# A change to a kernel

A Trainium2 kernel in Tile for eight cores. Each change is traced through the code before it is run; then its result is given, and at the end why.

## The inputs

From the reference program:

~~~python
D_MODEL = 2048
BATCH = 1
SEQ = 512
DEPTH = 1
CHUNK = 64
Q_BLOCK = 128
HEAD_DIM = 128
N_FOX_HEADS = D_MODEL // (2 * HEAD_DIM)
N_RET_HEADS = D_MODEL // (2 * HEAD_DIM)
D_FOX = N_FOX_HEADS * HEAD_DIM
D_RET = N_RET_HEADS * HEAD_DIM
D_MIX = D_FOX + D_RET
D_IN = 3 * D_FOX + N_FOX_HEADS + 4 * D_RET
N_GROUPS = 4
EXPERTS_PER_GROUP = 8
N_EXPERTS = N_GROUPS * EXPERTS_PER_GROUP
TOP_K = 2
D_EXPERT = D_MODEL // 4
MOE_BLOCK = 128
ROPE_BASE = 10000.0
EPS = 1e-6
FORGET_BIAS_INIT = 3.0
kernel_name = "hybrid_fox_retention_hmoe_adaln"
_drawn_inputs = setup_float32
def setup_float32(seed: int = 0) -> dict:
    key = jax.random.key(0)
    ks = jax.random.split(key, 20)
    L, D = DEPTH, D_MODEL
    nrm = jax.random.normal
    return {
        "x": nrm(ks[0], (BATCH, SEQ, D), jnp.float32),
        "c": nrm(ks[1], (BATCH, D), jnp.float32),
        "w_ada": nrm(ks[2], (L, D, 6 * D), jnp.float32) * D ** -0.5,
        "b_ada": 0.02 * nrm(ks[3], (L, 6 * D), jnp.float32),
        "norm1_w": 1.0 + 0.01 * nrm(ks[4], (L, D), jnp.float32),
        "w_in": nrm(ks[5], (L, D, D_IN), jnp.float32) * D ** -0.5,
        "forget_bias": FORGET_BIAS_INIT + 0.1 * nrm(ks[6], (L, N_FOX_HEADS), jnp.float32),
        "q_norm_w": 1.0 + 0.01 * nrm(ks[7], (L, HEAD_DIM), jnp.float32),
        "k_norm_w": 1.0 + 0.01 * nrm(ks[8], (L, HEAD_DIM), jnp.float32),
        "ret_norm_w": 1.0 + 0.01 * nrm(ks[9], (L, D_RET), jnp.float32),
        "w_out": nrm(ks[10], (L, D_MIX, D), jnp.float32) * D_MIX ** -0.5,
        "norm2_w": 1.0 + 0.01 * nrm(ks[11], (L, D), jnp.float32),
        "w_coarse": nrm(ks[12], (L, D, N_GROUPS), jnp.float32) * D ** -0.5,
        "b_coarse": 0.01 * nrm(ks[13], (L, N_GROUPS), jnp.float32),
        "w_fine": nrm(ks[14], (L, N_GROUPS, D, EXPERTS_PER_GROUP), jnp.float32) * D ** -0.5,
        "b_fine": 0.01 * nrm(ks[15], (L, N_GROUPS, EXPERTS_PER_GROUP), jnp.float32),
        "w1": nrm(ks[16], (L, N_EXPERTS, D, D_EXPERT), jnp.float32) * D ** -0.5,
        "w3": nrm(ks[17], (L, N_EXPERTS, D, D_EXPERT), jnp.float32) * D ** -0.5,
        "w2": nrm(ks[18], (L, N_EXPERTS, D_EXPERT, D), jnp.float32) * D_EXPERT ** -0.5,
    }
def setup_float32(seed=0):
    import zlib
    import numpy as np
    out = dict(_drawn_inputs(seed))
    spreads = {}
    factors = {'norm1_w': 4.779,
     'forget_bias': 2.883,
     'q_norm_w': 5.334,
     'k_norm_w': 4.419,
     'ret_norm_w': 3.284,
     'norm2_w': 2.886,
     'b_coarse': 3.705,
     'b_fine': 6.961}
    for name, (base, spread) in spreads.items():
        noise = np.random.default_rng([zlib.crc32(name.encode()), seed]).standard_normal(out[name].shape)
        drawn = base * np.exp(spread * noise) if base else spread * noise
        out[name] = __import__('jax').numpy.asarray(drawn.astype(out[name].dtype))
    for name, factor in factors.items():
        out[name] = (out[name] * factor).astype(out[name].dtype)
    return out
def setup_inputs():
    return {k: jnp.asarray(v).astype(jnp.bfloat16) for k, v in setup_float32(0).items()}
~~~

## The kernel

This version passes the check below.

~~~python
import numpy as np
import ml_dtypes
from contextlib import ExitStack
import concourse.bass as bass
import concourse.tile as tile
from concourse import mybir
from concourse.kernels.custom_comms.mesh import tile_mesh_allgather_device, tile_mesh_alltoall_device
F32 = mybir.dt.float32
BF = mybir.dt.bfloat16
F16 = mybir.dt.float16
AF = mybir.ActivationFunctionType
OP = mybir.AluOpType
AX = mybir.AxisListType
EPS = 1e-6
NEG = -1.0e30
GROUPS = [list(range(8))]
def input_shard_spec():
    return {}
def _consts():
    p = np.arange(128)
    c = {}
    k = np.arange(512)
    c["identb"] = np.eye(128, dtype=ml_dtypes.bfloat16)
    sel = np.zeros((12, 512), np.float32)
    for i in range(12):
        sel[i, (i % 4) * 128:(i % 4 + 1) * 128] = 1.0
    c["pack"] = np.concatenate([
        np.where(p[None, :] > p[:, None], NEG, 0.0),
        (p[:, None] < p[None, :]).astype(np.float32),
        np.broadcast_to(np.arange(1, 257, dtype=np.float32)[None, :], (128, 256)),
        -(p[:, None] <= p[None, :]).astype(np.float32)], 1).astype(ml_dtypes.bfloat16)
    c["selk"] = sel.astype(ml_dtypes.bfloat16)
    pos = np.arange(512, dtype=np.float32)
    theta = (np.float32(10000.0) ** (-np.arange(64, dtype=np.float32) / np.float32(64))).astype(np.float32)
    ang = (pos[:, None] * theta[None, :]).astype(np.float32)
    cs = np.stack([np.cos(ang), np.sin(ang)], 1).astype(np.float32)
    c["cs"] = cs.reshape(4, 128, 2, 64).transpose(1, 0, 2, 3).copy()
    lg = np.log(1.0 - 2.0 ** (-5.0 - np.arange(8)))
    d = k[None, :] - p[:, None]
    dt = np.where(d >= 0, np.exp(lg[:, None, None] * np.maximum(d, 0)) * 128.0 ** -0.5, 0.0)
    c["dt"] = dt.astype(np.float32)
    return c
def kernel(tc, ins, outs):
    nc = tc.nc
    out = outs[0]
    V, S, G, T, SY = nc.vector, nc.scalar, nc.gpsimd, nc.tensor, nc.sync
    PE = mybir.EngineType.PE
    pid = nc.partition_id()
    ds = bass.ds
    C = _consts()
    dc = {n: nc.inline_tensor(a, name="k_" + n) for n, a in C.items()}
    K = 1024
    es = ExitStack()
    with es:
        both = {mybir.EngineType.DVE, mybir.EngineType.Activation}
        keep = es.enter_context(tc.tile_pool(name="keep", bufs=1))
        big = es.enter_context(tc.tile_pool(name="big", bufs=1))
        tmp = es.enter_context(tc.tile_pool(name="tmp", bufs=2))
        ps = es.enter_context(tc.tile_pool(name="ps", bufs=8, space=bass.MemoryType.PSUM))
        es.enter_context(tc.manual_schedule(engines={PE, mybir.EngineType.SP}))
        def PS(shape, dt=F32):
            return ps.tile(shape, dt, name="psb", tag="b")
        def A(name, shape, dt, off):
            return big.tile(shape, dt, name=name, bufs=1, offset=int(off * K))
        def KP(name, shape, dt=F32):
            return keep.tile(shape, dt, name=name)
        def T2(name, shape, dt=F32):
            return tmp.tile(shape, dt, name=name, tag="t2", bufs=4)
        def T1(name, shape, dt=F16):
            return tmp.tile(shape, dt, name=name, tag="t1", bufs=6)
        epsc = KP("epsc", [128, 1])
        V.memset(epsc[:], EPS)
        def rsqrt(o, i, n):
            S.activation(o, i, AF.Ln, scale=1.0 / n, bias=epsc[:])
            S.activation(o, o, AF.Exp, scale=-0.5)
        stream = []
        def load(o, i, depth=3):
            d = SY.dma_start(o, i)
            if depth is None:
                return
            if len(stream) >= depth:
                tc.add_manual_dep(d.ins, stream[-depth].ins.name,
                                  mybir.DependencyInfo(mybir.DependencyClass.Sync, mybir.DependencyReason.DATA),
                                  reason="bounded number of loads in flight")
            stream.append(d)
        S.preload_act_table_set("natural_log_exp_and_others")
        vt = KP("vt", [128, 128], BF)
        ct = KP("ct", [128, 16], BF)
        ident = KP("ident", [128, 128], BF)
        fb = KP("fb", [128, 1], BF)
        qkr = KP("qkr", [128, 3, 128], BF)
        ba = ins["b_ada"][0].rearrange("(j c) -> j c", j=6)[:, ds(pid * 256, 256)]
        SY.dma_start(ident[:], dc["identb"][:, :])
        S.dma_start(ct[:], ins["c"][0].rearrange("(p k) -> p k", p=128))
        S.dma_start(vt[0:16, :], ins["norm1_w"][0].rearrange("(k p) -> k p", p=128))
        S.dma_start(vt[32:44, :], ba.rearrange("j (h p) -> j h p", p=128))
        S.dma_start(vt[16:32, :], ins["norm2_w"][0].rearrange("(k p) -> k p", p=128))
        wa_src = ins["w_ada"][0].rearrange("(p k) c -> p k c", k=16)
        wa = {}
        def load_ada(j, off, depth=3):
            wa[j] = A("wa%d" % j, [128, 16, 256], BF, off)
            for q in range(2):
                load(wa[j][:, q * 8:q * 8 + 8, :], wa_src[:, q * 8:q * 8 + 8, ds(pid * 256 + j * 2048, 256)], depth)
        xn = A("xn", [128, 4, 2048], BF, 0)
        x_src = ins["x"][0].rearrange("(t p) d -> p t d", p=128)
        load_ada(1, 96, 3)
        load_ada(0, 104, 3)
        for t in range(4):
            load(xn[:, t, :], x_src[:, t, :])
        win = [A("win%d" % i, [128, 16, 128], BF, 64 + 4 * i) for i in range(7)]
        wf = KP("wf", [128, 16, 8], BF)
        pack = KP("pack", [128, 640], BF)
        selk = KP("selk", [12, 512], BF)
        maskn, tri, iota, ntri = pack[:, 0:128], pack[:, 128:256], pack[:, 256:512], pack[:, 512:640]
        cst = A("cst", [128, 4, 2, 64], F32, 136)
        dtab = A("dtab", [128, 512], F32, 140)
        win_src = ins["w_in"][0].rearrange("(k p) c -> p k c", p=128)
        segs = dict(qa=0, ka=1024, va=2048, qb=3080, kb=4104, vb=5128, gb=6152)
        order = ["qa", "ka", "va", "qb", "kb", "gb", "vb"]
        for i, sname in enumerate(order):
            load(win[i][:], win_src[:, :, ds(pid * 128 + segs[sname], 128)])
            if i == 1:
                load(wf[:], win_src[:, :, 3072:3080], None)
                load(pack[:], dc["pack"][:, :], None)
                load(selk[:], dc["selk"][:, :], None)
                load(fb[:], ins["forget_bias"][0][ds(pid, 1)].partition_broadcast(128), None)
                load(qkr[:, 2, :], ins["ret_norm_w"][0][ds(pid * 128, 128)].partition_broadcast(128), None)
            if i == 0:
                load(qkr[:, 0, :], ins["q_norm_w"][0].partition_broadcast(128), None)
                load(qkr[:, 1, :], ins["k_norm_w"][0].partition_broadcast(128), None)
            if i == 3:
                load(cst[:], dc["cs"][:, :, :, :], None)
            if i == 4:
                load(dtab[:], dc["dt"][:, :, :][ds(pid, 1)].rearrange("o p q -> (o p) q"), None)
        wrb = KP("wrb", [128, 2, 36], BF)
        brow = KP("brow", [128, 36], BF)
        load_ada(4, 48)
        load(wrb[:, :, 0:4], ins["w_coarse"][0][ds(pid * 256, 256), :].rearrange("(h p) e -> p h e", p=128), None)
        load_ada(3, 56)
        for h in range(2):
            load(wrb[:, h, 4:36].rearrange("p (g e) -> p g e", g=4),
                 ins["w_fine"][0][:, ds(pid * 256 + h * 128, 128), :].rearrange("g p e -> p g e"), None)
        load(brow[:, 0:4], ins["b_coarse"][0].partition_broadcast(128), None)
        load(brow[:, 4:36], ins["b_fine"][0].rearrange("g e -> (g e)").partition_broadcast(128), None)
        load_ada(2, 112)
        load_ada(5, 120)
        wout = A("wout", [128, 16, 256], BF, 128)
        wo_src = ins["w_out"][0].rearrange("(k p) c -> p k c", p=128)
        for q in range(2):
            load(wout[:, q * 8:q * 8 + 8, :], wo_src[:, q * 8:q * 8 + 8, ds(pid * 256, 256)])
        wz = KP("wz", [128, 512], BF)
        V.memset(wz[:], 0.0)
        ones = KP("ones", [128, 128], BF)
        V.memset(ones[:], 1.0)
        nonef = KP("nonef", [128, 128])
        V.memset(nonef[:], -1.0)
        onef = KP("onef", [128, 1])
        V.memset(onef[:], 1.0)
        wts = []
        SLOT = [96, 16, 0, 64, 48, 80, 32]
        for e in range(4):
            for nm in ("w1", "w3", "w2"):
                i = len(wts)
                rows = 16 if nm != "w2" else 4
                cols = 512 if nm != "w2" else 2048
                wts.append(A("x%d" % i, [128, rows, cols], BF, SLOT[i % 7]))
        def load_w(i):
            e, nm = i // 3, ("w1", "w3", "w2")[i % 3]
            w = wts[i]
            src = ins[nm][0][ds(pid * 4 + e, 1)].rearrange("o (k p) f -> p (o k) f", p=128)
            for q in range(4):
                if nm == "w2":
                    load(w[:, :, q * 512:(q + 1) * 512], src[:, :, q * 512:(q + 1) * 512])
                else:
                    load(w[:, q * 4:(q + 1) * 4, :], src[:, q * 4:(q + 1) * 4, :])
        def warm(n):
            wp = PS([128, 512])
            for _ in range(n):
                T.matmul(wp[:], wz[:, 0:128], wz[:], start=True, stop=True)
        pv = PS([128, 64], BF)
        T.transpose(pv[:, 0:44], vt[0:44, :], ident[0:44, 0:44])
        vec = KP("vec", [128, 64])
        V.tensor_copy(vec[:, 0:44], pv[:, 0:44])
        ce = KP("ce", [128, 16])
        S.activation(ce[:], ct[:], AF.Exp, scale=-1.0)
        V.tensor_scalar(ce[:], ce[:], 1.0, None, OP.add)
        V.reciprocal(ce[:], ce[:])
        V.tensor_tensor(ce[:], ce[:], ct[:], OP.mult)
        chl = KP("chl", [128, 16, 2], BF)
        V.tensor_copy(chl[:, :, 0], ce[:])
        V.tensor_tensor(chl[:, :, 1], ce[:], chl[:, :, 0], OP.subtract)
        i16 = KP("i16", [128, 128], F16)
        V.tensor_copy(i16[:], ident[:])
        identf = KP("identf", [128, 128])
        V.tensor_copy(identf[:], ident[:])
        mods = KP("mods", [128, 6, 2])
        m2 = KP("m2", [128, 6, 2])
        def ada(js):
            pm = PS([128, 6, 2, 2])
            for a, j in enumerate(js):
                for h in range(2):
                    for k in range(16):
                        T.matmul(pm[:, a, h, :], wa[j][:, k, h * 128:(h + 1) * 128], chl[:, k, :],
                                 start=(k == 0), stop=(k == 15))
            for a, j in enumerate(js):
                V.tensor_reduce(m2[:, j, :], pm[:, a, :, :], AX.X, OP.add)
                V.tensor_tensor(mods[:, j, :], m2[:, j, :], vec[:, 32 + 2 * j:34 + 2 * j], OP.add)
        ada([1, 0])
        ev1 = KP("ev1", [128, 8, 4])
        snd1 = KP("snd1", [128, 4])
        V.tensor_copy(snd1[:], mods[:, 0:2, :].rearrange("p j h -> p (j h)"))
        tile_mesh_allgather_device(tc, ev1[:], snd1[:], "R p f -> S p R f", replica_groups=GROUPS, stream="1")
        a1 = KP("a1", [128, 8, 2])
        ssq = KP("ssq", [128, 8])
        rstd = KP("rstd", [128, 4])
        junk = A("junk", [128, 2, 2048], BF, 144)
        xh = A("xh", [128, 4, 2048], F16, 16)
        h1 = A("h1", [128, 16, 512], F16, 32)
        xo = A("xo", [128, 4, 256], BF, 160)
        xoT = KP("xoT", [128, 2, 512], BF)
        warm(8)
        xm = ExitStack()
        xm.enter_context(tc.manual_schedule(engines=both))
        for t in range(5):
            if t < 4:
                S.activation(junk[:, 0, 0:1280], xn[:, t, 0:1280], AF.Square, accum_out=ssq[:, t:t + 1])
                V.tensor_tensor_reduce(junk[:, 1, 0:768], xn[:, t, 1280:2048], xn[:, t, 1280:2048], 1.0, 0.0,
                                       OP.mult, OP.add, ssq[:, 4 + t:5 + t])
            if t > 0:
                V.tensor_scalar(xh[:, t - 1, :], xn[:, t - 1, :], rstd[:, t - 1:t], None, OP.mult)
            if t < 4:
                V.tensor_tensor(ssq[:, t:t + 1], ssq[:, t:t + 1], ssq[:, 4 + t:5 + t], OP.add)
                rsqrt(rstd[:, t:t + 1], ssq[:, t:t + 1], 2048.0)
        V.scalar_tensor_tensor(a1[:], ev1[:, :, 2:4], 1.0, vec[:, 0:16].rearrange("p (r h) -> p r h", h=2), OP.add, OP.mult)
        for t in range(4):
            G.tensor_copy(xo[:, t, :], xn[:, t, ds(pid * 256, 256)])
        for hf in range(2):
            for kk in range(8):
                px = PS([128, 2, 256], F16)
                for k in range(2):
                    for t in range(2):
                        c0 = (kk * 2 + k) * 128
                        T.transpose(px[:, k, t * 128:(t + 1) * 128], xh[:, hf * 2 + t, c0:c0 + 128], i16[:])
                for k2 in range(2):
                    k = kk * 2 + k2
                    sc, sh = a1[:, k // 2, k % 2:k % 2 + 1], ev1[:, k // 2, k % 2:k % 2 + 1]
                    o = h1[:, k, hf * 256:hf * 256 + 256]
                    if kk in (1, 4, 6):
                        S.activation(o, px[:, k2, :], AF.Identity, scale=sc, bias=sh)
                    else:
                        V.tensor_scalar(o, px[:, k2, :], sc, sh, OP.mult, OP.add)
            if hf == 0:
                warm(4)
        xm.close()
        va = KP("va", [128, 4, 128], F16)
        vb = KP("vb", [128, 4, 128], F16)
        wsg = KP("wsg", [128, 4, 128])
        qT = KP("qT", [128, 512], F16)
        kT = KP("kT", [128, 512], F16)
        qbT = KP("qbT", [128, 512], F16)
        kbT = KP("kbT", [128, 512], F16)
        wrow = KP("wrow", [128, 128])
        def seg(w, n=128):
            z = PS([128, 4, n])
            for t in range(4):
                for k in range(16):
                    T.matmul(z[:, t, :], h1[:, k, t * 128:(t + 1) * 128], w[:, k, 0:n], start=(k == 0), stop=(k == 15))
            return z
        def flip(nat, dst):
            pt = PS([128, 512], F16)
            for t in range(4):
                T.transpose(pt[:, t * 128:(t + 1) * 128], nat[:, t, :], i16[:])
            S.copy(dst, pt[:])
        def ssum(z, sname):
            sq = T2("sq_" + sname, [128, 4, 128])
            S.activation(sq[:], z[:], AF.Square)
            ss = tmp.tile([128, 4], F32, name="ss")
            V.tensor_reduce(ss[:], sq[:], AX.X, OP.add)
            rsqrt(ss[:], ss[:], 128.0)
            return ss
        def rope(z):
            co = cst[:, :, 0, :].unsqueeze(2).to_broadcast([128, 4, 2, 64])
            si = cst[:, :, 1, :].unsqueeze(2).to_broadcast([128, 4, 2, 64])
            zz = z[:].rearrange("p t (h c) -> p t h c", h=2)
            r1 = T2("r1", [128, 4, 2, 64])
            r2 = T2("r2", [128, 4, 2, 64])
            V.tensor_tensor(r1[:], zz, co, OP.mult)
            V.tensor_tensor(r2[:], zz, si, OP.mult)
            nat = T1("natr", [128, 4, 128])
            V.tensor_tensor(nat[:, :, 0:64], r1[:, :, 0, :], r2[:, :, 1, :], OP.subtract)
            V.tensor_tensor(nat[:, :, 64:128], r1[:, :, 1, :], r2[:, :, 0, :], OP.add)
            return nat
        zq = seg(win[0])
        sq_ = ssum(zq, "q")
        V.scalar_tensor_tensor(wrow[:], qkr[:, 0, :], 128.0 ** -0.5, qkr[:, 1, :], OP.mult, OP.mult)
        qn = T1("qn", [128, 4, 128])
        for t in range(4):
            V.scalar_tensor_tensor(qn[:, t, :], zq[:, t, :], sq_[:, t:t + 1], wrow[:], OP.mult, OP.mult)
        for h in range(2):
            px = PS([128, 512], BF)
            for t in range(4):
                T.transpose(px[:, t * 128:(t + 1) * 128], xo[:, t, h * 128:(h + 1) * 128], ident[:])
            S.copy(xoT[:, h, :], px[:])
        zk = seg(win[1])
        sk_ = ssum(zk, "k")
        kn = T1("kn", [128, 4, 128])
        V.tensor_tensor(kn[:], zk[:], sk_[:].unsqueeze(2).to_broadcast([128, 4, 128]), OP.mult)
        zf = seg(wf, 8)
        ntrf = KP("ntrf", [128, 128])
        V.tensor_copy(ntrf[:], ntri)
        fbf = KP("fbf", [128, 1])
        V.tensor_copy(fbf[:], fb[:])
        fz = KP("fz", [128, 4])
        V.tensor_scalar(fz[:], zf[:, :, ds(pid, 1)].rearrange("p t o -> p (t o)"), fbf[:], None, OP.add)
        na = KP("na", [128, 4])
        V.scalar_tensor_tensor(na[:], fz[:], -1.0, fz[:], OP.mult, OP.min)
        S.activation(na[:], na[:], AF.Exp)
        S.activation(na[:], na[:], AF.Ln, bias=1.0)
        lf = KP("lf", [128, 4])
        V.scalar_tensor_tensor(lf[:], fz[:], 0.0, na[:], OP.min, OP.subtract)
        flip(qn, qT[:])
        zv = seg(win[2])
        S.copy(va[:], zv[:])
        flip(kn, kT[:])
        pc = PS([128, 4])
        T.matmul(pc[:], ntrf[:], lf[:], start=True, stop=False, skip_group_check=True)
        for d in range(1, 4):
            T.matmul(pc[:, d:4], nonef[:], lf[:, 0:4 - d], start=False, stop=(d == 3), skip_group_check=True)
        n3 = KP("n3", [128, 3, 4], BF)
        cr = KP("cr", [128, 4])
        V.tensor_copy(cr[:], pc[:])
        V.tensor_copy(n3[:, 0, :], cr[:])
        V.tensor_tensor(cr[:], cr[:], n3[:, 0, :], OP.subtract)
        V.tensor_copy(n3[:, 1, :], cr[:])
        V.tensor_tensor(cr[:], cr[:], n3[:, 1, :], OP.subtract)
        V.tensor_copy(n3[:, 2, :], cr[:])
        pcT = PS([12, 128], BF)
        T.transpose(pcT[:], n3[:].rearrange("p a b -> p (a b)"), ident[:])
        cT = KP("cT", [12, 128], BF)
        V.tensor_copy(cT[:], pcT[:])
        mineF = KP("mineF", [128, 512], F16)
        mineR = KP("mineR", [128, 512], F16)
        phs = []
        def fox_scores(t):
            n = (t + 1) * 128
            sp = PS([128, 512])
            T.matmul(sp[:, 0:n], qT[:, t * 128:n], kT[:, 0:n], start=True, stop=False, skip_group_check=True)
            T.matmul(sp[:, t * 128:n], ident[:], maskn, start=False, stop=False, skip_group_check=True)
            for k in range(t + 1):
                T.matmul(sp[:, k * 128:(k + 1) * 128], selk[:, k * 128:(k + 1) * 128], cT[:],
                         start=False, stop=(k == t), skip_group_check=True)
            mx = tmp.tile([128, 1], F32, name="mx", bufs=4)
            V.tensor_reduce(mx[:], sp[:, 0:n], AX.X, OP.max, negate=True)
            ph = T1("ph", [128, 512])
            l = tmp.tile([128, 1], F32, name="l", bufs=4)
            S.activation(ph[:, 0:n], sp[:, 0:n], AF.Exp, bias=mx[:], accum_out=l[:])
            V.reciprocal(l[:], l[:])
            V.tensor_scalar(ph[:, 0:n], ph[:, 0:n], l[:], None, OP.mult)
            phs.append(ph)
        pts = {}
        def fox_T(t):
            pp = PS([128, 4, 128], F16)
            for k in range(t + 1):
                T.transpose(pp[:, k, :], phs[t][:, k * 128:(k + 1) * 128], i16[:])
            pts[t] = T1("pTt", [128, 4, 128])
            S.copy(pts[t][:, 0:t + 1, :], pp[:, 0:t + 1, :])
        def fox_PV(t):
            po = PS([128, 128])
            for k in range(t + 1):
                T.matmul(po[:], va[:, k, :], pts[t][:, k, :], start=(k == 0), stop=(k == t))
            V.tensor_copy(mineF[:, t * 128:(t + 1) * 128], po[:])
        zqb = seg(win[3])
        for t in range(4):
            fox_scores(t)
        zkb = seg(win[4])
        qbn = rope(zqb)
        for t in range(4):
            fox_T(t)
        for t in range(4):
            fox_PV(t)
        evF = A("evF", [128, 8, 512], F16, 144)
        tile_mesh_allgather_device(tc, evF[:], mineF[:], "R p f -> S p R f", replica_groups=GROUPS, stream="F")
        kbn = rope(zkb)
        flip(qbn, qbT[:])
        zg = seg(win[5])
        eg = T2("eg", [128, 4, 128])
        V.tensor_scalar(eg[:], zg[:], -1.0, 40.0, OP.mult, OP.min)
        S.activation(eg[:], eg[:], AF.Exp)
        S.activation(eg[:], eg[:], AF.Ln, bias=1.0)
        S.activation(eg[:], eg[:], AF.Exp, scale=-1.0)
        V.tensor_tensor(wsg[:], zg[:], eg[:], OP.mult)
        V.tensor_tensor(wsg[:], wsg[:], qkr[:, 2, :].unsqueeze(1).to_broadcast([128, 4, 128]), OP.mult)
        flip(kbn, kbT[:])
        PTr = A("PTr", [128, 4, 512], F16, 160)
        for k in range(4):
            st = PS([128, 512])
            n = 512 - 128 * k
            T.matmul(st[:, 0:n], kbT[:, k * 128:(k + 1) * 128], qbT[:, k * 128:512], start=True, stop=True)
            V.tensor_tensor(PTr[:, k, k * 128:512], st[:, 0:n], dtab[:, 0:n], OP.mult)
        zvb = seg(win[6])
        S.copy(vb[:], zvb[:])
        po = PS([128, 4, 128])
        for t in range(4):
            for k in range(t + 1):
                T.matmul(po[:, t, :], PTr[:, k, t * 128:(t + 1) * 128], vb[:, k, :], start=(k == 0), stop=(k == t))
        so_ = ssum(po, "o")
        ob = T1("ob", [128, 4, 128])
        for t in range(4):
            V.scalar_tensor_tensor(ob[:, t, :], po[:, t, :], so_[:, t:t + 1], wsg[:, t, :], OP.mult, OP.mult)
        ada([4, 3])
        flip(ob, mineR[:])
        evR = A("evR", [128, 8, 512], F16, 152)
        tile_mesh_allgather_device(tc, evR[:], mineR[:], "R p f -> S p R f", replica_groups=GROUPS, stream="R")
        pms = [PS([128, 512]) for _ in range(2)]
        ada([2, 5])
        for h in range(2):
            for r in range(8):
                T.matmul(pms[h][:], wout[:, r, h * 128:(h + 1) * 128], evF[:, r, :], start=(r == 0), stop=False)
        a2o = KP("a2o", [128, 2])
        V.scalar_tensor_tensor(a2o[:], mods[:, 4, :], 1.0, vec[:, ds(pid * 2 + 16, 2)], OP.add, OP.mult)
        wrp = KP("wrp", [128, 2, 36])
        wrf = KP("wrf", [128, 2, 36])
        sh2b = T2("sh2b", [128, 2, 128])
        for h in range(2):
            V.tensor_scalar(wrp[:, h, :], wrb[:, h, :], a2o[:, h:h + 1], None, OP.mult)
            V.tensor_copy(wrf[:, h, :], wrb[:, h, :])
            V.tensor_copy(sh2b[:, h, :], mods[:, 3, h:h + 1].to_broadcast([128, 128]))
        pg = PS([128, 36])
        for h in range(2):
            T.matmul(pg[:], sh2b[:, h, :], wrf[:, h, :], start=(h == 0), stop=(h == 1))
        snd3 = KP("snd3", [128, 190])
        V.tensor_copy(snd3[:, 148:154], mods[:, 3:6, :].rearrange("p j h -> p (j h)"))
        V.tensor_copy(snd3[:, 154:190], pg[:, 0:36])
        warm(2)
        for i in range(7):
            load_w(i)
        x1T = A("x1T", [128, 2, 512], F32, 136)
        sqT = A("sqT", [128, 2, 512], BF, 140)
        x1b = A("x1b", [128, 2, 512], BF, 160)
        x1s = A("x1s", [128, 4, 256], BF, 162)
        for h in range(2):
            for r in range(8):
                T.matmul(pms[h][:], wout[:, 8 + r, h * 128:(h + 1) * 128], evR[:, r, :], start=False, stop=(r == 7))
            V.scalar_tensor_tensor(x1T[:, h, :], pms[h][:], mods[:, 2, h:h + 1], xoT[:, h, :], OP.mult, OP.add)
            S.activation(sqT[:, h, :], x1T[:, h, :], AF.Square)
            V.tensor_copy(x1b[:, h, :], x1T[:, h, :])
        pl = PS([128, 4, 37])
        for h in range(2):
            for t in range(4):
                T.matmul(pl[:, t, 0:36], x1T[:, h, t * 128:(t + 1) * 128], wrp[:, h, :],
                         start=(h == 0 and t == 0), stop=(h == 1), skip_group_check=True)
        for h in range(2):
            for t in range(4):
                T.matmul(pl[:, t, 36:37], sqT[:, h, t * 128:(t + 1) * 128], ones[:, 0:1],
                         start=False, stop=(h == 1), skip_group_check=True)
        V.tensor_copy(snd3[:, 0:148], pl[:].rearrange("p a b -> p (a b)"))
        ev3 = A("ev3", [128, 8, 190], F32, 144)
        tile_mesh_allgather_device(tc, ev3[:], snd3[:], "R p f -> S p R f", replica_groups=GROUPS, stream="3")
        pxb = PS([128, 4, 256], BF)
        for t in range(4):
            for h in range(2):
                T.transpose(pxb[:, t, h * 128:(h + 1) * 128], x1b[:, h, t * 128:(t + 1) * 128], ident[:])
        S.copy(x1s[:], pxb[:])
        xall = A("xall", [128, 8, 1024], BF, 112)
        tile_mesh_allgather_device(tc, xall[:], x1s[:].rearrange("p t c -> p (t c)"), "R p f -> S p R f", replica_groups=GROUPS, stream="x")
        dyn = [PS([128, 4, 128]) for _ in range(6)]
        for d in dyn:
            V.memset(d[:], 0.0)
        dyn_i = [0]
        def DB():
            dyn_i[0] += 1
            return dyn[dyn_i[0] % 6]
        es.enter_context(tc.manual_schedule(engines=both))
        lsum = KP("lsum", [128, 148])
        V.tensor_reduce(lsum[:], ev3[:, :, 0:148].rearrange("p r f -> p f r"), AX.X, OP.add)
        bias = KP("bias", [128, 36])
        V.tensor_reduce(bias[:], ev3[:, :, 154:190].rearrange("p r f -> p f r"), AX.X, OP.add)
        V.tensor_tensor(bias[:], bias[:], brow[:], OP.add)
        ev2 = KP("ev2", [128, 8, 6])
        V.tensor_copy(ev2[:], ev3[:, :, 148:154])
        g2c = KP("g2c", [128, 8, 2])
        V.tensor_copy(g2c[:], ev2[:, :, 4:6])
        a2 = KP("a2", [128, 8, 2])
        V.scalar_tensor_tensor(a2[:], ev2[:, :, 2:4], 1.0, vec[:, 16:32].rearrange("p (r h) -> p r h", h=2), OP.add, OP.mult)
        l4 = lsum[:].rearrange("p (t f) -> p t f", t=4)
        rs2 = KP("rs2", [128, 4])
        rsqrt(rs2[:], l4[:, :, 36], 2048.0)
        lg = KP("lg", [128, 4, 36])
        for t in range(4):
            V.scalar_tensor_tensor(lg[:, t, :], l4[:, t, 0:36], rs2[:, t:t + 1], bias[:], OP.mult, OP.add)
        cm = KP("cm", [128, 4])
        V.tensor_reduce(cm[:], lg[:, :, 0:4], AX.X, OP.max)
        dcx = KP("dcx", [128, 4, 4])
        V.tensor_tensor(dcx[:], lg[:, :, 0:4], cm[:].unsqueeze(2).to_broadcast([128, 4, 4]), OP.subtract)
        gneg = KP("gneg", [128, 4, 4])
        V.tensor_scalar(gneg[:], dcx[:], 0.0, NEG, OP.is_lt, OP.mult)
        fm = KP("fm", [128, 4, 32])
        V.tensor_tensor(fm[:].rearrange("p t (g e) -> p t g e", g=4), lg[:, :, 4:36].rearrange("p t (g e) -> p t g e", g=4),
                        gneg[:].unsqueeze(3).to_broadcast([128, 4, 4, 8]), OP.add)
        t1 = KP("t1", [128, 4])
        V.tensor_reduce(t1[:], fm[:], AX.X, OP.max)
        k1 = KP("k1", [128, 4, 32])
        V.tensor_tensor(k1[:], fm[:], t1[:].unsqueeze(2).to_broadcast([128, 4, 32]), OP.is_equal)
        fm2 = KP("fm2", [128, 4, 32])
        V.scalar_tensor_tensor(fm2[:], k1[:], 2 * NEG, fm[:], OP.mult, OP.add)
        t2_ = KP("t2_", [128, 4])
        V.tensor_reduce(t2_[:], fm2[:], AX.X, OP.max)
        ecx = KP("ecx", [128, 4, 4])
        S.activation(ecx[:], dcx[:], AF.Exp)
        pgr = KP("pgr", [128, 4])
        ed = KP("ed", [128, 4])
        V.tensor_tensor(ed[:], t2_[:], t1[:], OP.subtract)
        S.activation(ed[:], ed[:], AF.Exp)
        sil = KP("sil", [128, 4])
        S.activation(sil[:], ed[:], AF.Silu)
        k2 = KP("k2", [128, 4, 32])
        V.tensor_tensor(k2[:], fm2[:], t2_[:].unsqueeze(2).to_broadcast([128, 4, 32]), OP.is_equal)
        k1o, k2o = k1[:, :, ds(pid * 4, 4)], k2[:, :, ds(pid * 4, 4)]
        sel = KP("sel", [128, 4, 4], BF)
        V.tensor_tensor(sel[:], k1o, k2o, OP.add)
        ssel = KP("ssel", [128, 4], BF)
        with nc.allow_low_precision("small whole numbers are exact in bf16"):
            V.tensor_reduce(ssel[:], sel[:].rearrange("p t e -> p e t"), AX.X, OP.add)
        warm(26)
        pp_ = PS([128, 32])
        s2 = sel[:].rearrange("p t e -> p (t e)")
        T.matmul(pp_[:, 0:16], tri, s2, start=True, stop=False, skip_group_check=True)
        for d in range(1, 4):
            T.matmul(pp_[:, 4 * d:16], ones[:], s2[:, 0:16 - 4 * d], start=False, stop=(d == 3), skip_group_check=True)
        T.matmul(pp_[:, 16:20], ones[:], ssel[:], start=True, stop=True, skip_group_check=True)
        for d in range(1, 4):
            T.matmul(pp_[:, 20 + d:24], ones[:], ssel[:, 0:4 - d], start=(d == 1), stop=(d == 3), skip_group_check=True)
        warm(8)
        pos1 = KP("pos1", [128, 4, 4])
        V.tensor_scalar(pos1[:].rearrange("p t e -> p (t e)"), pp_[:, 0:16], 1.0, None, OP.add)
        cntf = KP("cntf", [128, 8])
        V.memset(cntf[:, 4:5], 0.0)
        V.tensor_scalar(cntf[:, 0:4], pp_[:, 16:20], 1.0, 128.0, OP.max, OP.min)
        V.tensor_scalar(cntf[:, 5:8], pp_[:, 21:24], 0.0, 256.0, OP.max, OP.min)
        V.tensor_scalar(cntf[:, 7:8], cntf[:, 7:8], 128.0, None, OP.max)
        cnt = KP("cnt", [128, 8], mybir.dt.int32)
        V.tensor_copy(cnt[:], cntf[:])
        srs = KP("srs", [128, 4, 4])
        V.tensor_tensor(srs[:], sel[:], rs2[:].unsqueeze(2).to_broadcast([128, 4, 4]), OP.mult)
        nsrs = KP("nsrs", [128, 4])
        V.tensor_scalar(nsrs[:], srs[:, :, 3], -1.0, None, OP.mult)
        Gm = A("Gm", [128, 4, 4, 128], BF, 156)
        Sg = A("Sg", [128, 4, 256], BF, 152)
        ST = A("ST", [128, 2, 512], BF, 160)
        XG = A("XG", [128, 16, 4, 128], BF, 128)
        YT = A("YT", [128, 16, 384], BF, 112)
        Y = A("Y", [128, 2, 2048], BF, 144)
        for t in range(4):
            for e in range(4):
                if e == 3:
                    ga = T1("ga", [128, 128], F32)
                    S.activation(ga[:], iota[:, 0:128], AF.Abs, scale=-1.0, bias=pos1[:, t, e:e + 1])
                    S.activation(Gm[:, t, e, :], ga[:], AF.Relu, scale=nsrs[:, t:t + 1], bias=srs[:, t, e:e + 1])
                else:
                    V.tensor_scalar(Gm[:, t, e, :], iota[:, 0:128], pos1[:, t, e:e + 1], srs[:, t, e:e + 1], OP.is_equal, OP.mult)
        safe = "the vector engine clamps every value before it is stored"
        def regs(eng, a, b, lo, hi):
            return nc.values_load_multi_w_load_instructions(
                cnt[0:1, a:b], engines=[eng], min_val=lo, max_val=hi,
                skip_runtime_bounds_check_because=safe)[1]
        n_pe = regs(PE, 0, 4, 1, 128)
        s_v = regs(mybir.EngineType.DVE, 4, 7, 0, 256)
        s_s = regs(mybir.EngineType.Activation, 7, 8, 128, 256)
        RE = [T.shape_register(e) for e in range(4)]
        for e in range(4):
            T.move_shape([RE[e]], [[(1, n_pe[e])]])
        def first(k, m_, w, p_):
            for m in range(4):
                T.matmul(p_[:, m, :].shape_from_register(RE[m_]), w[:, k, m * 128:(m + 1) * 128],
                         XG[:, k, m_, :].shape_from_register(RE[m_]),
                         start=(k == 0 and m == 0), stop=(k == 15), skip_group_check=True)
        V.tensor_reduce(pgr[:], ecx[:], AX.X, OP.add)
        gd = KP("gd", [128, 4])
        V.scalar_tensor_tensor(gd[:], ed[:], 1.0, pgr[:], OP.add, OP.mult)
        V.reciprocal(gd[:], gd[:])
        V.tensor_tensor(ed[:], ed[:], gd[:], OP.mult)
        gp1 = KP("gp1", [128, 4, 4])
        u1 = KP("u1", [128, 4, 4])
        u2 = KP("u2", [128, 4, 4])
        g1p = KP("g1p", [128, 4])
        g2p = KP("g2p", [128, 4])
        V.tensor_tensor(gp1[:], pos1[:], cntf[:, 4:8].unsqueeze(1).to_broadcast([128, 4, 4]), OP.add)
        V.tensor_tensor(u1[:], k1o, gp1[:], OP.mult)
        V.tensor_tensor(u2[:], k2o, gp1[:], OP.mult)
        V.tensor_reduce(g1p[:], u1[:], AX.X, OP.add)
        V.tensor_reduce(g2p[:], u2[:], AX.X, OP.add)
        def gates(t, part):
            if part == 0:
                V.tensor_scalar(Sg[:, t, :], iota, g1p[:, t:t + 1], gd[:, t:t + 1], OP.is_equal, OP.mult)
            if part == 1:
                gbt[t] = T1("gb", [128, 256], BF)
                V.tensor_scalar(gbt[t][:], iota, g2p[:, t:t + 1], ed[:, t:t + 1], OP.is_equal, OP.mult)
            if part == 2:
                V.tensor_tensor(Sg[:, t, :], Sg[:, t, :], gbt[t][:], OP.add)
        gbt = {}
        acc0 = [dyn[4], dyn[5]]
        for k in range(18):
            if k < 16:
                px = dyn[k % 4]
                for t in range(4):
                    for e in range(4):
                        T.matmul(px[:, e, :].shape_from_register(RE[e]),
                                 xall[:, k // 2, t * 256 + (k % 2) * 128:t * 256 + (k % 2) * 128 + 128],
                                 Gm[:, t, e, :].shape_from_register(RE[e]), start=(t == 0 and e == 0), stop=(t == 3), skip_group_check=True)
                sc, sh = a2[:, k // 2, k % 2:k % 2 + 1], ev2[:, k // 2, k % 2:k % 2 + 1]
                if k % 2:
                    S.activation(XG[:, k, :, :], px[:], AF.Identity, scale=sc, bias=sh)
                else:
                    V.tensor_scalar(XG[:, k, :, :], px[:], sc, sh, OP.mult, OP.add)
                gates(k // 4, k % 4)
            if k >= 2:
                first(k - 2, 0, wts[0], acc0[0])
                first(k - 2, 0, wts[1], acc0[1])
        x1o = A("x1o", [128, 4, 256], BF, 158)
        for q in range(4):
            G.tensor_copy(x1o[:, q, :], xall[:, ds(2 * q + pid % 2, 1), ds(pid // 2 * 256, 256)].rearrange("p o c -> p (o c)"))
        g2s = g2c[:].rearrange("p r h -> p (r h)")
        Pf = A("Pf", [128, 3, 2048], F32, 80)
        Pb = A("Pb", [128, 2048], BF, 104)
        PY = [A("PY%d" % q, [128, 8, 256], BF, 32 + 4 * q) for q in range(4)]
        RY = [A("RY%d" % q, [128, 8, 256], BF, 16 + 4 * q) for q in range(4)]
        FA = [A("FA%d" % q, [128, 8, 256], BF, 128 + 4 * q) for q in range(4)]
        fin = [A("fin%d" % q, [128, 256], BF, 156 + q * 0.5) for q in range(4)]
        def hidden(e):
            if e == 0:
                pa, pb = acc0
            else:
                pa, pb = DB(), DB()
                for w, p_ in ((wts[3 * e], pa), (wts[3 * e + 1], pb)):
                    for k in range(16):
                        first(k, e, w, p_)
                        if e == 3 and k % 4 == 3 and (k < 15 or w is wts[9]):
                            warm(2)
            sa = T2("sa", [128, 4, 128])
            S.activation(sa[:], pa[:], AF.Silu)
            hid = T1("hid", [128, 4, 128], BF)
            V.tensor_tensor(hid[:], sa[:], pb[:], OP.mult)
            return hid
        def wide(e, q):
            py = DB()
            for j in range(4):
                cb = q * 4 + j
                for m in range(4):
                    T.matmul(py[:, j, :].shape_from_register(RE[e]), wts[3 * e + 2][:, m, cb * 128:(cb + 1) * 128],
                             hids[e][:, m, :].shape_from_register(RE[e]), start=(m == 0), stop=(m == 3))
            if e == 3:
                for j in range(4):
                    cb = q * 4 + j
                    S.activation(YT[:, cb, ds(s_s[0], 128)], py[:, j, :], AF.Identity, scale=g2s[:, cb:cb + 1])
            else:
                V.tensor_tensor(YT[:, q * 4:q * 4 + 4, ds(s_v[e], 128)], py[:],
                                g2s[:, q * 4:q * 4 + 4].unsqueeze(2).to_broadcast([128, 4, 128]), OP.mult)
        def turn(b, q):
            pt = PS([128, 512], BF)
            for j in range(4):
                T.transpose(pt[:, j * 128:(j + 1) * 128], YT[:, q * 4 + j, b * 128:(b + 1) * 128], ident[:])
            S.copy(Y[:, b, q * 512:(q + 1) * 512], pt[:])
        def pre(q):
            cs = slice(q * 512, q * 512 + 512)
            for t in range(4):
                pd = DB()[:].rearrange("p a b -> p (a b)")
                T.matmul(pd, ST[:, 0, t * 128:(t + 1) * 128], Y[:, 0, cs], start=True, stop=True)
                if t == 3:
                    S.copy(Pb[:, cs], pd)
                else:
                    (S.copy if t == 1 else V.tensor_copy)(Pf[:, t, cs], pd)
        def combine(q):
            cs = slice(q * 512, q * 512 + 512)
            for t in (0, 3, 1, 2):
                pd = DB()[:].rearrange("p a b -> p (a b)")
                o = PY[q][:, t * 2:t * 2 + 2, :].rearrange("p s c -> p (s c)")
                T.matmul(pd, ST[:, 1, t * 128:(t + 1) * 128], Y[:, 1, cs], start=True, stop=(t < 3))
                if t == 3:
                    T.matmul(pd, ident[:], Pb[:, cs], start=False, stop=True)
                    S.copy(o, pd)
                else:
                    V.tensor_tensor(o, pd, Pf[:, t, cs], OP.add)
            tile_mesh_alltoall_device(tc, RY[q][:], PY[q][:], "R p S f -> S p R f", replica_groups=GROUPS, stream="y%d" % q)
        def total(q):
            pf_ = PS([128, 256])
            for r in range(8):
                T.matmul(pf_[:], ident[:], RY[q][:, r, :], start=(r == 0), stop=False)
            T.matmul(pf_[:], ident[:], x1o[:, q, :], start=False, stop=True)
            V.tensor_copy(fin[q][:], pf_[:])
            tile_mesh_allgather_device(tc, FA[q][:], fin[q][:], "R p f -> S p R f", replica_groups=GROUPS, stream="f%d" % q)
            (SY if q % 2 else S).dma_start(
                out[0].rearrange("(t p) (q c) -> q p t c", p=128, q=4)[q],
                FA[q][:].rearrange("p (t h) c -> p t (h c)", t=4))
        hids = {0: hidden(0)}
        load_w(7)
        load_w(8)
        hids[1] = hidden(1)
        for q in range(4):
            wide(0, q)
        load_w(9)
        load_w(10)
        load_w(11)
        for x in range(2):
            pst = PS([128, 512], BF)
            for t in range(4):
                T.transpose(pst[:, t * 128:(t + 1) * 128], Sg[:, t, x * 128:(x + 1) * 128], ident[:])
            S.copy(ST[:, x, :], pst[:])
        for q in range(4):
            wide(1, q)
        hids[2] = hidden(2)
        for q in range(4):
            wide(2, q)
            if q > 0:
                turn(0, q - 1)
            if q > 1:
                pre(q - 2)
        turn(0, 3)
        pre(2)
        pre(3)
        hids[3] = hidden(3)
        wide(3, 0)
        warm(1)
        wide(3, 1)
        turn(1, 0)
        for q in range(4):
            if q < 2:
                wide(3, q + 2)
            if q < 3:
                turn(1, q + 1)
            combine(q)
        for q in range(4):
            total(q)
~~~

## The check

Each version is built for the chip and then run in the instruction-level simulator with its race detector on. The run must end, and the outputs must be finite and agree with the reference within bounds. A version can fail by a data race, a semaphore race, a deadlock, NaN or inf, wrong values, a read of memory that it has not written, or a refusal by the build. The simulator fills memory that was never written with NaN and refuses most reads of bytes that still belong to an earlier tile. Tile gives a tile its slot at its first write; tiles of one tag take their slots in the order in which the code first writes them, while other ready work may be reordered; a deadlock over slots is found when the kernel is built.

## Change 1, to the kernel above

~~~diff
--- before.py
+++ after.py
@@ -255,10 +255,10 @@
         va = KP("va", [128, 4, 128], F16)
         vb = KP("vb", [128, 4, 128], F16)
         wsg = KP("wsg", [128, 4, 128])
-        qT = KP("qT", [128, 512], F16)
-        kT = KP("kT", [128, 512], F16)
-        qbT = KP("qbT", [128, 512], F16)
-        kbT = KP("kbT", [128, 512], F16)
+        qT = A("qT", [128, 512], F16, 92)
+        kT = A("kT", [128, 512], F16, 93)
+        qbT = A("qbT", [128, 512], F16, 94)
+        kbT = A("kbT", [128, 512], F16, 95)
         wrow = KP("wrow", [128, 128])
         def seg(w, n=128):
             z = PS([128, 4, n])
@@ -338,8 +338,8 @@
         T.transpose(pcT[:], n3[:].rearrange("p a b -> p (a b)"), ident[:])
         cT = KP("cT", [12, 128], BF)
         V.tensor_copy(cT[:], pcT[:])
-        mineF = KP("mineF", [128, 512], F16)
-        mineR = KP("mineR", [128, 512], F16)
+        mineF = A("mineF", [128, 512], F16, 142)
+        mineR = A("mineR", [128, 512], F16, 143)
         phs = []
         def fox_scores(t):
             n = (t + 1) * 128
@@ -544,12 +544,12 @@
         V.tensor_tensor(srs[:], sel[:], rs2[:].unsqueeze(2).to_broadcast([128, 4, 4]), OP.mult)
         nsrs = KP("nsrs", [128, 4])
         V.tensor_scalar(nsrs[:], srs[:, :, 3], -1.0, None, OP.mult)
-        Gm = A("Gm", [128, 4, 4, 128], BF, 156)
-        Sg = A("Sg", [128, 4, 256], BF, 152)
-        ST = A("ST", [128, 2, 512], BF, 160)
+        Gm = A("Gm", [128, 4, 4, 128], BF, 150)
+        Sg = A("Sg", [128, 4, 256], BF, 156)
+        ST = KP("ST", [128, 2, 512], BF)
         XG = A("XG", [128, 16, 4, 128], BF, 128)
-        YT = A("YT", [128, 16, 384], BF, 112)
-        Y = A("Y", [128, 2, 2048], BF, 144)
+        YT = A("YT", [128, 16, 384], BF, 144)
+        Y = A("Y", [128, 2, 2048], BF, 156)
         for t in range(4):
             for e in range(4):
                 if e == 3:
@@ -580,6 +580,24 @@
         V.reciprocal(gd[:], gd[:])
         V.tensor_tensor(ed[:], ed[:], gd[:], OP.mult)
         gp1 = KP("gp1", [128, 4, 4])
+        flag = KP("flag", [128, 4])
+        V.tensor_reduce(flag[:, 0:1], pp_[:, 16:20], AX.X, OP.max)
+        V.tensor_scalar(flag[:, 0:1], flag[:, 0:1], 128.5, None, OP.is_gt)
+        V.scalar_tensor_tensor(flag[:, 1:2], pp_[:, 23:24], 128.0, pp_[:, 19:20], OP.max, OP.add)
+        V.tensor_scalar(flag[:, 1:2], flag[:, 1:2], 256.5, None, OP.is_gt)
+        V.tensor_tensor(flag[:, 2:3], flag[:, 0:1], flag[:, 1:2], OP.max)
+        V.tensor_scalar(flag[:, 3:4], flag[:, 2:3], -1.0, 1.0, OP.mult, OP.add)
+        flagi = KP("flagi", [128, 1], mybir.dt.int32)
+        V.tensor_copy(flagi[:], flag[:, 2:3])
+        gate = KP("gate", [128, 4, 4])
+        gat2 = KP("gat2", [128, 4, 4])
+        V.tensor_tensor(gate[:], k1o, gd[:].unsqueeze(2).to_broadcast([128, 4, 4]), OP.mult)
+        V.tensor_tensor(gat2[:], k2o, ed[:].unsqueeze(2).to_broadcast([128, 4, 4]), OP.mult)
+        V.tensor_tensor(gate[:], gate[:], gat2[:], OP.add)
+        gdz = KP("gdz", [128, 4])
+        edz = KP("edz", [128, 4])
+        V.tensor_scalar(gdz[:], gd[:], flag[:, 3:4], None, OP.mult)
+        V.tensor_scalar(edz[:], ed[:], flag[:, 3:4], None, OP.mult)
         u1 = KP("u1", [128, 4, 4])
         u2 = KP("u2", [128, 4, 4])
         g1p = KP("g1p", [128, 4])
@@ -591,10 +609,10 @@
         V.tensor_reduce(g2p[:], u2[:], AX.X, OP.add)
         def gates(t, part):
             if part == 0:
-                V.tensor_scalar(Sg[:, t, :], iota, g1p[:, t:t + 1], gd[:, t:t + 1], OP.is_equal, OP.mult)
+                V.tensor_scalar(Sg[:, t, :], iota, g1p[:, t:t + 1], gdz[:, t:t + 1], OP.is_equal, OP.mult)
             if part == 1:
                 gbt[t] = T1("gb", [128, 256], BF)
-                V.tensor_scalar(gbt[t][:], iota, g2p[:, t:t + 1], ed[:, t:t + 1], OP.is_equal, OP.mult)
+                V.tensor_scalar(gbt[t][:], iota, g2p[:, t:t + 1], edz[:, t:t + 1], OP.is_equal, OP.mult)
             if part == 2:
                 V.tensor_tensor(Sg[:, t, :], Sg[:, t, :], gbt[t][:], OP.add)
         gbt = {}
@@ -616,7 +634,7 @@
             if k >= 2:
                 first(k - 2, 0, wts[0], acc0[0])
                 first(k - 2, 0, wts[1], acc0[1])
-        x1o = A("x1o", [128, 4, 256], BF, 158)
+        x1o = KP("x1o", [128, 4, 256], BF)
         for q in range(4):
             G.tensor_copy(x1o[:, q, :], xall[:, ds(2 * q + pid % 2, 1), ds(pid // 2 * 256, 256)].rearrange("p o c -> p (o c)"))
         g2s = g2c[:].rearrange("p r h -> p (r h)")
@@ -625,7 +643,7 @@
         PY = [A("PY%d" % q, [128, 8, 256], BF, 32 + 4 * q) for q in range(4)]
         RY = [A("RY%d" % q, [128, 8, 256], BF, 16 + 4 * q) for q in range(4)]
         FA = [A("FA%d" % q, [128, 8, 256], BF, 128 + 4 * q) for q in range(4)]
-        fin = [A("fin%d" % q, [128, 256], BF, 156 + q * 0.5) for q in range(4)]
+        fin = [KP("fin%d" % q, [128, 256], BF) for q in range(4)]
         def hidden(e):
             if e == 0:
                 pa, pb = acc0
@@ -681,6 +699,49 @@
                 else:
                     V.tensor_tensor(o, pd, Pf[:, t, cs], OP.add)
             tile_mesh_alltoall_device(tc, RY[q][:], PY[q][:], "R p S f -> S p R f", replica_groups=GROUPS, stream="y%d" % q)
+        def everything():
+            h2T = A("h2T", [128, 16, 512], BF, 128)
+            sw = [A("sw%d" % i, [128, 16, 128], BF, 32 + 4 * i) for i in range(2)]
+            sw2 = A("sw2", [128, 4, 512], BF, 40)
+            sh = A("shid", [128, 4, 512], BF, 44)
+            dg = [T1("dg", [128, 128], BF) for _ in range(4)]
+            for t in range(4):
+                V.tensor_scalar(dg[t][:], ident[:], rs2[:, t:t + 1], None, OP.mult)
+            for k in range(16):
+                px = PS([128, 512])
+                for t in range(4):
+                    T.matmul(px[:, t * 128:(t + 1) * 128],
+                             xall[:, k // 2, t * 256 + (k % 2) * 128:t * 256 + (k % 2) * 128 + 128], dg[t][:], start=True, stop=True)
+                V.tensor_scalar(h2T[:, k, :], px[:], a2[:, k // 2, k % 2:k % 2 + 1], ev2[:, k // 2, k % 2:k % 2 + 1], OP.mult, OP.add)
+            for e in range(4):
+                def src(nm):
+                    return ins[nm][0][ds(pid * 4 + e, 1)].rearrange("o (k p) f -> p (o k) f", p=128)
+                for m in range(4):
+                    pp2 = []
+                    for i, nm in enumerate(("w1", "w3")):
+                        S.dma_start(sw[i][:], src(nm)[:, :, m * 128:(m + 1) * 128])
+                        p2 = PS([128, 512])
+                        for k in range(16):
+                            T.matmul(p2[:], sw[i][:, k, :], h2T[:, k, :], start=(k == 0), stop=(k == 15))
+                        pp2.append(p2)
+                    sa = T2("sa", [128, 512])
+                    S.activation(sa[:], pp2[0][:], AF.Silu)
+                    V.tensor_tensor(sh[:, m, :], sa[:], pp2[1][:], OP.mult)
+                for q in range(4):
+                    S.dma_start(sw2[:], src("w2")[:, :, q * 512:(q + 1) * 512])
+                    for j in range(4):
+                        cb = q * 4 + j
+                        p2 = PS([128, 512])
+                        for m in range(4):
+                            T.matmul(p2[:], sw2[:, m, j * 128:(j + 1) * 128], sh[:, m, :], start=(m == 0), stop=(m == 3))
+                        yt = T1("yt", [128, 512], BF)
+                        S.activation(yt[:], p2[:], AF.Identity, scale=g2s[:, cb:cb + 1])
+                        pt = PS([128, 4, 128], BF)
+                        for t in range(4):
+                            T.transpose(pt[:, t, :], yt[:, t * 128:(t + 1) * 128], ident[:])
+                        for t in range(4):
+                            o = Pb[:, cb * 128:(cb + 1) * 128] if t == 3 else Pf[:, t, cb * 128:(cb + 1) * 128]
+                            V.scalar_tensor_tensor(o, pt[:, t, :], gate[:, t, e:e + 1], o, OP.mult, OP.add)
         def total(q):
             pf_ = PS([128, 256])
             for r in range(8):
@@ -717,16 +778,18 @@
         turn(0, 3)
         pre(2)
         pre(3)
+        full = nc.values_load(flagi[0:1, 0:1], engines=(PE, mybir.EngineType.DVE, mybir.EngineType.Activation), min_val=0, max_val=1,
+                              skip_runtime_bounds_check_because="the vector engine wrote 0 or 1")
+        with tc.If(full != 0):
+            everything()
         hids[3] = hidden(3)
-        wide(3, 0)
-        warm(1)
-        wide(3, 1)
-        turn(1, 0)
-        for q in range(4):
-            if q < 2:
-                wide(3, q + 2)
-            if q < 3:
-                turn(1, q + 1)
-            combine(q)
+        for f, x in ((wide, 0), (warm, 1), (wide, 1), (turn, 0), (turn, 1), (combine, 0), (wide, 2), (combine, 1), (wide, 3), (turn, 2),
+                     (combine, 2), (turn, 3), (combine, 3)):
+            if f is wide:
+                wide(3, x)
+            elif f is turn:
+                turn(1, x)
+            else:
+                f(x)
         for q in range(4):
             total(q)
~~~

### Trace

1. The hunks in order.
- qT, kT, qbT and kbT move from keep to big at KiB 92, 93, 94 and 95.
- mineF and mineR move to 142 and 143.
- Gm moves to 150, Sg to 156, YT to 144 and Y to 156. ST moves to keep.
- New small tiles flag, flagi, gate, gat2, gdz and edz appear. Two flag instructions read `pp_`.
- `gates` uses gdz and edz in place of gd and ed.
- x1o and fin move to keep.
- `everything()` is new: h2T at 128, sw at 32 and 36, sw2 at 40, shid at 44; tags t1, t2 and b.
- The tail gets `values_load`, `tc.If`, a call of `everything()` before `hids[3] = hidden(3)`, and a new order of wide, turn and combine.

2. Do the four q/k tiles collide? Each is 512*2 = 1 KiB, so together they cover 92 to 96. The last win tile, `win6`, covers 88 to 92. The later owner is `x5` at 80 to 96, loaded by `load_w(5)`. That load stands after the last reader, the `st` matmul on `kbT` and `qbT`, so it has to wait for those reads. No collision.

3. mineF and mineR cover 142 to 144. dtab is 512*4 = 2 KiB, at 140 to 142, and junk starts at 144. The next owner of 142 to 144 is XG, 16*4*128*2 = 16 KiB at 128 to 144. XG is first written in the k loop, behind the "F" and "R" gathers in the code. Those bytes are free by then.

4. Gm is 4 KiB at 150 to 154. ev3 is 8*190*4 = 6080 bytes from 144, ending below 150. The earlier owner evR (152 to 160) had its last read in the second `pms` loop. Sg at 156 to 158 also sits on evR's old bytes. Closed.

5. YT is 16*384*2 = 12 KiB at 144 to 156, over ev3 and Gm. Its first write is in `wide(0, 0)`. Gm's last reader is the gather matmul at k = 15, and ev3 was copied into lsum, bias and ev2 earlier. Y is 8 KiB at 156 to 164, over Sg, x1b and x1s. Its first write is `turn(0, 0)`, after the Sg transposes into ST. x1s was sent by the "x" gather. All earlier reads precede in the code.

6. Why did YT leave 112? xall holds 112 to 128 and is now read inside `everything()`. No tile after the change is first written there before that call. That part is consistent.

7. The flag lines. `V.scalar_tensor_tensor(flag[:, 1:2], pp_[:, 23:24], 128.0, pp_[:, 19:20], OP.max, OP.add)` takes two tensor inputs, both in PSUM. The Trainium skill's PSUM page says a VectorE instruction may take at most one, and that the second is read as zeros with no error reported. So column 19, the count of expert 3, may be taken as 0, and the flag of a total above 256 could be missed. This breaks a chip rule. Whether the builder refuses it is not shown. With a second operand of 0, flag[:, 1] would be max(c23, 128) > 256.5, a weaker test; the flag may stay 0 either way on this input.

8. PSUM tag "b" has 8 slots. Six are the dyn tiles, so two remain. `pp_` now lives until the flag reads, and `warm(8)` takes the other slot. After the flags both are free. Within `everything()`, px alternates; then pp2 holds two p2 tiles, released by the Silu and the product; then p2 and pt use two. No tile needs a third. Tag t1 has six buffers: four dg and then rotating yt. hids[0] to hids[2] are already consumed by their `wide` calls. These counts fit.

9. What lies under sw, sw2 and shid, 32 to 48? `x6` there (e = 2, w1) is last read in `hidden(2)`, which precedes. PY at 32 to 48 is written later, in `combine`. Pf (80 to 104) and Pb (104 to 108) are first written in `pre(0)` to `pre(3)`, all before the call. `x9` at 0 to 16, `x10` at 64 to 80 and `x11` at 48 to 64 stay untouched.

10. What lies under h2T? It is 16*512*2 = 16 KiB at 128 to 144, the very range of XG. Are XG's readers finished? `first` reads `XG[:, k, m_, :]`. `hidden(e)` with e > 0 calls `first(k, e, w, p_)` for k = 0 to 15. Expert 0 is read in the k loop; experts 1 and 2 in `hidden(1)` and `hidden(2)`. Expert 3 is read in `hidden(3)`, and that call stands after the `tc.If` block: `everything()` first, then `hids[3] = hidden(3)`. So XG still has 2*16*4 = 128 matmul reads to come when h2T is first written.

11. What follows from that overlap? A tile's release depends on all its accessors, and a tile takes its slot at its first write. h2T's first write is `V.tensor_scalar(h2T[:, 0, :], ...)` in the If. It needs XG released, which needs the last PE matmul of `hidden(3)`.

PE is in `manual_schedule`, and DVE and Activation were added by `es.enter_context(tc.manual_schedule(engines=both))`, so they keep code order. PE's matmuls `T.matmul(p2[:], sw[i][:, k, :], h2T[:, k, :])` stand before `hidden(3)`, and they wait for h2T. So h2T waits for `hidden(3)`, and `hidden(3)` stands behind the readers of h2T. The If is also scheduled as one unit, so `hidden(3)`'s matmuls cannot be slipped inside it. The cycle is closed whatever `full` holds, since allocation is done while building.

12. Could it instead end as a stale read? That would need h2T to take bytes still owned by XG, and `hidden(3)` would then read another tile's data. Slot assignment holding to releases makes the cycle come first. How offset tiles are placed inside the builder is not printed, so the stale read remains a lesser possibility.

13. The tail order. `combine(0)` needs Y[:, 1, 0:512] from `turn(1, 0)`, which comes before it. `turn(1, 2)` precedes `combine(2)`, and `turn(1, 3)` precedes `combine(3)`. `wide(3, 2)` precedes `turn(1, 2)`, and `wide(3, 3)` precedes `turn(1, 3)`. FA at 128 to 144 comes after `hidden(3)`. Nothing fails here.

14. Weighing. The certain fault is the shared range 128 to 144: h2T is first written before XG's last readers on in-order engines, a cycle over slots that the build should find. The double PSUM input in step 7 ranks second, as a possible earlier refusal or a wrong flag. A stale read of XG ranks third. The forecast is a deadlock.

Verdict before the run: it deadlocks (chance of passing: 5 in 100).

### Result

The version deadlocked.

~~~text
concourse.bass_interp.DeadlockException: Deadlock detected!
Tile psb_2764 (needed by I-2750, BassTileConditionalBlock from kernel.py::783) is waiting for a slot of tag 'b' of pool 'ps' (bufs=8); only 6 of that tag's slots are held (by psb_1531, psb_1532, psb_1533, psb_1534, psb_1535, psb_1536), but this control-flow block can't start until as many are free as its body uses.
If the tiles on a line above must be live at the same time, raise bufs= for their tag or give some of them another tag.
~~~

## Trying a fix

The message names a PSUM fault that step 8 missed. The conditional block I-2750 needs psb_2764, probably its first `px`. Tag 'b' has 8 slots, and psb_1531 to psb_1536 are the six `dyn` tiles, which live on into `combine`. Two slots remain. Step 8 counted two tiles live at once, but the block must find free at its start as many slots as its body uses, and the `PS` calls of `everything()` ask for more. The `t1` tiles could meet the same rule. The body should use the `dyn` tiles and fixed SBUF bytes; a larger `bufs` is impossible with 8 banks. Step 11 holds as well: h2T at 128 waits for XG, which `hidden(3)` reads after the block, so this patch puts that call first. Step 7's second PSUM input goes through SBUF.

~~~diff
--- before.py
+++ after.py
@@ -584,5 +584,6 @@
         V.tensor_reduce(flag[:, 0:1], pp_[:, 16:20], AX.X, OP.max)
         V.tensor_scalar(flag[:, 0:1], flag[:, 0:1], 128.5, None, OP.is_gt)
-        V.scalar_tensor_tensor(flag[:, 1:2], pp_[:, 23:24], 128.0, pp_[:, 19:20], OP.max, OP.add)
+        V.tensor_copy(flag[:, 3:4], pp_[:, 19:20])
+        V.scalar_tensor_tensor(flag[:, 1:2], pp_[:, 23:24], 128.0, flag[:, 3:4], OP.max, OP.add)
         V.tensor_scalar(flag[:, 1:2], flag[:, 1:2], 256.5, None, OP.is_gt)
         V.tensor_tensor(flag[:, 2:3], flag[:, 0:1], flag[:, 1:2], OP.max)
@@ -705,13 +706,15 @@
             sw2 = A("sw2", [128, 4, 512], BF, 40)
             sh = A("shid", [128, 4, 512], BF, 44)
-            dg = [T1("dg", [128, 128], BF) for _ in range(4)]
+            dg = A("dg", [128, 4, 128], BF, 108)
+            yt = A("yt", [128, 512], BF, 109)
+            sa = A("saf", [128, 512], F32, 110)
             for t in range(4):
-                V.tensor_scalar(dg[t][:], ident[:], rs2[:, t:t + 1], None, OP.mult)
+                V.tensor_scalar(dg[:, t, :], ident[:], rs2[:, t:t + 1], None, OP.mult)
             for k in range(16):
-                px = PS([128, 512])
+                px = DB()[:].rearrange("p a b -> p (a b)")
                 for t in range(4):
                     T.matmul(px[:, t * 128:(t + 1) * 128],
-                             xall[:, k // 2, t * 256 + (k % 2) * 128:t * 256 + (k % 2) * 128 + 128], dg[t][:], start=True, stop=True)
-                V.tensor_scalar(h2T[:, k, :], px[:], a2[:, k // 2, k % 2:k % 2 + 1], ev2[:, k // 2, k % 2:k % 2 + 1], OP.mult, OP.add)
+                             xall[:, k // 2, t * 256 + (k % 2) * 128:t * 256 + (k % 2) * 128 + 128], dg[:, t, :], start=True, stop=True)
+                V.tensor_scalar(h2T[:, k, :], px, a2[:, k // 2, k % 2:k % 2 + 1], ev2[:, k // 2, k % 2:k % 2 + 1], OP.mult, OP.add)
             for e in range(4):
                 def src(nm):
@@ -721,23 +724,21 @@
                     for i, nm in enumerate(("w1", "w3")):
                         S.dma_start(sw[i][:], src(nm)[:, :, m * 128:(m + 1) * 128])
-                        p2 = PS([128, 512])
+                        p2 = DB()[:].rearrange("p a b -> p (a b)")
                         for k in range(16):
-                            T.matmul(p2[:], sw[i][:, k, :], h2T[:, k, :], start=(k == 0), stop=(k == 15))
+                            T.matmul(p2, sw[i][:, k, :], h2T[:, k, :], start=(k == 0), stop=(k == 15))
                         pp2.append(p2)
-                    sa = T2("sa", [128, 512])
-                    S.activation(sa[:], pp2[0][:], AF.Silu)
-                    V.tensor_tensor(sh[:, m, :], sa[:], pp2[1][:], OP.mult)
+                    S.activation(sa[:], pp2[0], AF.Silu)
+                    V.tensor_tensor(sh[:, m, :], sa[:], pp2[1], OP.mult)
                 for q in range(4):
                     S.dma_start(sw2[:], src("w2")[:, :, q * 512:(q + 1) * 512])
                     for j in range(4):
                         cb = q * 4 + j
-                        p2 = PS([128, 512])
+                        p2 = DB()[:].rearrange("p a b -> p (a b)")
                         for m in range(4):
-                            T.matmul(p2[:], sw2[:, m, j * 128:(j + 1) * 128], sh[:, m, :], start=(m == 0), stop=(m == 3))
-                        yt = T1("yt", [128, 512], BF)
-                        S.activation(yt[:], p2[:], AF.Identity, scale=g2s[:, cb:cb + 1])
-                        pt = PS([128, 4, 128], BF)
+                            T.matmul(p2, sw2[:, m, j * 128:(j + 1) * 128], sh[:, m, :], start=(m == 0), stop=(m == 3))
+                        S.activation(yt[:], p2, AF.Identity, scale=g2s[:, cb:cb + 1])
+                        pt = DB()
                         for t in range(4):
-                            T.transpose(pt[:, t, :], yt[:, t * 128:(t + 1) * 128], ident[:])
+                            T.matmul(pt[:, t, :], yt[:, t * 128:(t + 1) * 128], ident[:], start=True, stop=True)
                         for t in range(4):
                             o = Pb[:, cb * 128:(cb + 1) * 128] if t == 3 else Pf[:, t, cb * 128:(cb + 1) * 128]
@@ -781,7 +782,7 @@
         full = nc.values_load(flagi[0:1, 0:1], engines=(PE, mybir.EngineType.DVE, mybir.EngineType.Activation), min_val=0, max_val=1,
                               skip_runtime_bounds_check_because="the vector engine wrote 0 or 1")
+        hids[3] = hidden(3)
         with tc.If(full != 0):
             everything()
-        hids[3] = hidden(3)
         for f, x in ((wide, 0), (warm, 1), (wide, 1), (turn, 0), (turn, 1), (combine, 0), (wide, 2), (combine, 1), (wide, 3), (turn, 2),
                      (combine, 2), (turn, 3), (combine, 3)):
~~~

The block then takes no slot of tags b, t1 or t2. Its `dyn` tiles already exist, and XG has no reader left when h2T is written. The new tiles fill 108 to 112, above Pb, where `x7` was last read in `hidden(2)`; nothing is placed there later. The identity matmul gives fp32 transposes of `yt`, because a bf16 transpose cannot write an fp32 `dyn` tile. The remaining risk is the block itself: its dependencies, its DMAs and the reordered tail have not yet run. Chance of passing: 66 in 100.

The patched version was refused by the build.

~~~text
ValueError: tc.If if_I-2904: instruction I-8175 in arm block tile_context_88_test_kernel_if_I-2904_false executes on engine SP, but the condition value is only available on Activation, DVE, PE — engines without the condition value skip the If's arms entirely, so this work would never execute and anything synchronizing with it would deadlock at the join. Make the condition value available on SP (e.g. values_load(..., engines=...) or alloc_registers(..., engines=...) that include it), or move this work out of the If.
~~~

### A second try, on top of the first

The first fault is gone: the message names no slot of tag 'b', and the build now reaches its check of the `tc.If` arms, where a second fault that the deadlock hid shows. In if_I-2904, instruction I-8175 of the false arm executes on SP, but `full` is loaded on PE, DVE and Activation only. The change writes no `else` arm, so I-8175 was added by the build. It is likely padding for the counts of the true arm's `S.dma_start` loads into `sw` and `sw2`, which the skipped arm must also supply at the join. An engine without the value skips both arms, so that work would never execute. The line at fault is the change's `values_load(flagi[0:1, 0:1], engines=...)`. The repair gives SP the value; the arms can stay as they are.

~~~diff
--- before.py
+++ after.py
@@ -780,5 +780,5 @@
         pre(2)
         pre(3)
-        full = nc.values_load(flagi[0:1, 0:1], engines=(PE, mybir.EngineType.DVE, mybir.EngineType.Activation), min_val=0, max_val=1,
+        full = nc.values_load(flagi[0:1, 0:1], engines=(PE, mybir.EngineType.DVE, mybir.EngineType.Activation, mybir.EngineType.SP), min_val=0, max_val=1,
                               skip_runtime_bounds_check_because="the vector engine wrote 0 or 1")
         hids[3] = hidden(3)
~~~

With the value on SP the false arm's instruction executes, which is what the message asks for. SP keeps code order, and `load_w(7)` to `load_w(11)` stand before the load of `flagi`, so no weight load that `hidden(3)` or `wide(3, 0)` needs is held behind the If. The risks are another engine that the check had not reached, such as Pool, and faults in the body or the join that the refusal hid. Chance of passing: 66 in 100.

The patched version passed the check.

The pass confirms that the value on SP answers the refusal; the patched version was not run on a chip. What I-8175 does is still a guess about the build. The patch cures the fault for the check and keeps the change's fallback. It gives up the rotation of `yt` and `sa` over the buffers of tags t1 and t2, and SP now waits for `flagi`. No output shows whether `full` was 1 in the run, so the pass does not show that the values `everything()` computes are right. Whether moving `hidden(3)` or mending the flag line was needed, no run tested alone.

## Why change 1 failed

The rule that decides the case is in the first message: a block starts only when as many of a tag's slots are free as its body uses for tiles that do not exist before it. The failing `everything()` calls `PS` 176 times: 16 for `px`, and for each of four experts 8 for the hidden layer and 32 for `p2` and `pt`. The message does not print how many of the 8 slots this body counts as using, but it is more than the two that were free. Before the change no `tc.If` stood here, so `PS` tiles came and went singly.

The second rule is in the refusal: every engine that executes anything in an arm needs the condition value, and that includes work which the build adds to an arm the code leaves empty.

On a chip. The build stops while the instructions are being ordered, so no program exists and nothing reaches a chip.

The trace in hindsight. The outcome was foreseen from a cause that the message does not name: steps 10, 11 and 14 blame `h2T` over XG in pool `big`, while the message names tag 'b' of pool `ps`.

Step 8 is where the real place was closed. "No tile needs a third" and "These counts fit" count tiles live at once and do not ask what the whole block must find free before it starts. Step 11 did see that the If is scheduled as one unit, but did not apply this to tag "b". No step asked which engines work in the arms, which the refusal then turned on.

The XG cycle was not tested alone; the patched version removes it by calling `hidden(3)` before the block. The two PSUM inputs of step 7 are a real breach of the PSUM page's rule, but neither message names them; the patched version copies column 19 to SBUF first. Step 12's stale read is ruled out: when tiles placed by offset overlap, Tile makes the first write of the later one wait for the last use of the tiles written earlier on its bytes. The same rule makes the cycle of step 11 real, although the message names the other fault.

To carry over. When a change puts tile allocations inside a `tc.If`, subtract the slots held by earlier tiles that are still used in or after the block from that tag's `bufs`, and compare the rest with how many of the tag's slots the whole body uses for tiles that do not exist before it, which can be more than the number of tiles live at once. Then check that the condition value is loaded on every engine that works in either arm, the build's own additions included.
